# A change to a kernel

A Trainium2 kernel in raw Bass. Each change is traced through the code before it is run; then its result is given, and at the end why.

## The inputs

From the reference program:

~~~python
D_MODEL = 1024
BATCH = 1
SEQ = 256
DEPTH = 1
HEAD_DIM = 64
N_DIFF_HEADS = D_MODEL // 2 // (2 * HEAD_DIM)
DIFF_WIDTH = N_DIFF_HEADS * 2 * HEAD_DIM
N_DIL_HEADS = D_MODEL // 2 // HEAD_DIM
DIL_WIDTH = N_DIL_HEADS * HEAD_DIM
MIX_WIDTH = DIFF_WIDTH + DIL_WIDTH
DIL_PATTERNS = ((128, 1), (512, 4), (2048, 16))
N_BUCKETS = 32
REL_MAX_DIST = 1024
Q_BLOCK = 128
N_EXPERTS = 16
EC_K = 2
D_FF = 256 * ((8 * D_MODEL // 3 + 255) // 256)
NORM_EPS = 1e-6
SUBLN_EPS = 1e-5
NEG = -1e30
DEPTH_2 = 2
GRID_W = 64
CTX_LEN = 256
N_MIXERS = 3
ROPE_THETA = 10000.0
LN_EPS = 1e-5
RMS_EPS = 1e-6
D_FF_2 = 4 * D_MODEL
MLA_HEADS = 8
MLA_Q_RANK = 512
MLA_KV_RANK = 256
MLA_NOPE = 128
MLA_ROPE = 64
MLA_V = 128
NA_HEADS = 16
NA_HEAD_DIM = D_MODEL // NA_HEADS
NA_WIN_ROWS = 8
NA_WIN_COLS = 16
GQA_HEAD_DIM = 128
GQA_Q_HEADS = D_MODEL // GQA_HEAD_DIM
GQA_KV_HEADS = GQA_Q_HEADS // 4
GQA_GROUP = GQA_Q_HEADS // GQA_KV_HEADS
_drawn_inputs = setup_inputs
def setup_inputs(seed=0):
    out = dict(first_inputs(seed))
    for name, value in second_inputs(seed + 1).items():
        if name != "x":
            out[name + "_2"] = value
    return out
def setup_inputs(seed=0):
    import zlib
    import numpy as np
    out = dict(_drawn_inputs(seed))
    spreads = {}
    factors = {'lam_q1': 3.134,
     'lam_q2': 8.0,
     'subln_g': 4.225,
     'norm2_g': 3.586,
     'norm_f_g': 2.85,
     'mla_q_norm_2': 8.0,
     'mla_kv_norm_2': 8.0,
     'na_b_qkv_2': 8.0,
     'na_rpb_2': 8.0}
    for name, (base, spread) in spreads.items():
        noise = np.random.default_rng([zlib.crc32(name.encode()), seed]).standard_normal(out[name].shape)
        drawn = base * np.exp(spread * noise) if base else spread * noise
        out[name] = __import__('jax').numpy.asarray(drawn.astype(out[name].dtype))
    for name, factor in factors.items():
        out[name] = (out[name] * factor).astype(out[name].dtype)
    return out
~~~

## The kernel

This version passes the check below. Parts that the changes do not touch are left out, as marked.

~~~python
from contextlib import ExitStack
import numpy as np
import concourse.bass as bass
from concourse import mybir
F32 = mybir.dt.float32
ALU = mybir.AluOpType
ACT = mybir.ActivationFunctionType
AX = mybir.AxisListType
P = 128
D = 1024
KC = D // P
S = 256
NT = S // P
# ... lines 14 to 16 left out
N_IN = 3 * D
# ... lines 18 to 22 left out
MLA_HEADS, Q_RANK, KV_RANK, NOPE, ROPE = 8, 512, 256, 128, 64
# ... lines 24 to 32 left out
ADA_W = N_IN // 8
# ... lines 34 to 36 left out
V_ADA, V_N1, V_N2, V_C, V_SUB, V_QN, V_KVN, V_BQKV, V_LN, V_NF, V_ALL = 0, 96, 104, 112, 128, 129, 133, 135, 159, 223, 231
# ... lines 38 to 62 left out
class Steps:
    def __init__(self, sem, names):
        self.sem, self.names, self.done = sem, list(names), 0
    def __call__(self, name):
        assert self.names[self.done] == name, (self.names[self.done], name)
        self.done += 1
        return 1
    def at(self, name):
        return self.names.index(name) + 1
class Count:
    def __init__(self, sem):
        self.sem, self.n = sem, 0
    def take(self, k):
        self.n += k
        return self.n - k
class Job:
    def __init__(self, mms, evac, on, last_of=()):
        self.mms, self.evac, self.on, self.last_of = mms, evac, on, last_of
def build(nc, A):
    ctx = ExitStack()
    with nc.Block(no_gpsimd_drain=True) as block, ctx:
        def sem(name):
            return ctx.enter_context(nc.semaphore(name))
        def sb(name, shape, on=None):
            return (on or ctx).enter_context(nc.sbuf_tensor(name, [P] + list(shape), F32))
        ps = ctx.enter_context(nc.psum_tensor("ps", [P, 8, 512], F32))
# ... lines 89 to 92 left out
        modc = sb("modc", [2, 48, 2])
        small = sb("small", [64])
        zeros = sb("zeros", [P])
        cx = sb("cx", [NT, D])
        kTc = sb("kTc", [KC, S])
        kpeTc = sb("kpeTc", [S])
        vac = sb("vac", [NT, D])
# ... lines 100 to 103 left out
        slot_loaded = [sem(f"slot{i}_loaded") for i in range(SLOTS)]
        job_done = Count(sem("job_done"))
        job_act = Count(sem("job_act_evac"))
        job_dve = Count(sem("job_dve_evac"))
# ... lines 108 to 114 left out
        ada_done = Count(sem("ada_done"))
# ... lines 116 to 123 left out
        def plan(src, cols):
            n = len(pieces)
            pieces.append((src, cols))
            loads[n % SLOTS] += 1
            arrival[n] = 16 * loads[n % SLOTS]
            return n
        class Loop:
# ... lines 131 to 150 left out
            def feed(self, sp):
                assert fed[0] == self.n0 + SLOTS, (fed[0], self.n0)
                n = len(self.srcs)
                def load(m, i, after, turn):
# ... lines 155 to 159 left out
                    sp.wait_ge(s, turn * per + value)
# ... lines 161 to 169 left out
        def slot(n, cols):
            return ring[:, n % SLOTS, 0:cols]
# ... lines 172 to 186 left out
        class Run:
# ... lines 188 to 196 left out
            def out_of(self, eng, i):
                j = self.jobs[i]
                s = job_act if j.on == "act" else job_dve
                eng.wait_ge(s.sem, self.first[j.on] + self.pos[i])
            def finished(self, eng):
                for on, s in (("act", job_act), ("dve", job_dve)):
                    if self.count[on]:
                        eng.wait_ge(s.sem, self.first[on] + self.count[on])
            def pe(self, pe, lo=0, hi=None):
                seen = set()
                for i, j in list(enumerate(self.jobs))[lo:hi]:
                    if i >= len(self.banks):
                        self.out_of(pe, i - len(self.banks))
                    bank = ps[:, self.banks[i % len(self.banks)], :]
                    for (rows, lo, hi), lhsT, rhs, start, stop, tr, piece in j.mms:
                        if piece is not None and piece not in seen:
                            arrived(pe, piece)
                            seen.add(piece)
                        if tr:
                            last = nc.tensor.transpose(bank[0:rows, lo:hi], lhsT, rhs)
                        else:
                            last = nc.tensor.matmul(bank[0:rows, lo:hi], lhsT, rhs, start=start, stop=stop)
                    last.then_inc(job_done.sem, 1)
                    for piece in j.last_of:
                        released[piece] = (job_done.sem, self.base + i + 1)
            def ev(self, eng, on, lo=0, hi=None):
                for i, j in list(enumerate(self.jobs))[lo:hi]:
                    if j.on == on:
                        eng.wait_ge(job_done.sem, self.base + i + 1)
                        s = job_act if on == "act" else job_dve
                        j.evac(ps[:, self.banks[i % len(self.banks)], :]).then_inc(s.sem, 1)
        class Pass(Run):
            def __init__(self, jobs, banks, per, used=None):
                super().__init__(jobs, banks)
                self.per, self.used = per, used
            def part(self, i):
                w = 512 // self.per
                return ps[:, self.banks[i // self.per], w * (i % self.per):w * (i % self.per) + w]
            def pe(self, pe, free=None, beside=None, lo=0, hi=None):
                depth = len(self.jobs[0].mms)
                for k in range(depth)[lo:hi]:
                    if beside is not None:
                        beside(k)
                    for i, j in enumerate(self.jobs):
                        if k == 0 and free is not None:
                            free(pe, i)
                        _, lhsT, rhs, _, _, _, piece = j.mms[k]
                        if i == 0:
                            arrived(pe, piece)
                        last = nc.tensor.matmul(self.part(i), lhsT, rhs, start=(k == 0 and i % self.per == 0),
                                                stop=(k == depth - 1), skip_group_check=True)
                        if k == depth - 1:
                            last.then_inc(job_done.sem, 1)
                    if self.used is not None:
                        if k < depth - 1:
                            last.then_inc(self.used, 1)
                            released[piece] = (self.used, k + 1)
                        else:
                            released[piece] = (job_done.sem, self.base + len(self.jobs))
            def ev(self, eng, on):
                for i, j in enumerate(self.jobs):
                    if j.on == on:
                        eng.wait_ge(job_done.sem, self.base + (i // self.per + 1) * self.per)
                        j.evac(self.part(i)).then_inc((job_act if on == "act" else job_dve).sem, 1)
# ... lines 261 to 268 left out
            def pe(self, pe, normed):
                for t in range(NT):
                    normed(pe, t)
                    for c in range(KC):
                        last = nc.tensor.transpose(self.part(c)[:, t * P:t * P + P], self.y[:, t, c * P:(c + 1) * P], ident)
                        if t == NT - 1:
                            last.then_inc(job_done.sem, 1)
# ... lines 276 to 289 left out
        def turn(i, out, scale=None, bias=None, cols=None):
            if i % 2 == 0:
                return to_act(out, 1.0 if scale is None else scale, 0.0 if bias is None else bias, cols), "act"
            return to_dve(out, scale, bias, cols), "dve"
# ... lines 294 to 300 left out
        def vc(i):
            return vcol[:, i:i + 1]
        class Attention:
# ... lines 304 to 311 left out
            def finished(self, eng):
                eng.wait_ge(out_done.sem, self.b["o"] + len(self.units))
            def pe(self, pe):
                for _ in self.pe_units(pe):
                    pass
            def pe_units(self, pe):
# ... lines 318 to 335 left out
                def times_values(u):
                    nt, nk = self.units[u]["nt"], 4 // self.units[u]["nt"]
# ... lines 338 to 379 left out
            def dve_units(self, dve, own, tally):
# ... lines 381 to 388 left out
                def results(u):
# ... lines 390 to 392 left out
                    for t in range(unit["nt"]):
                        out = unit["out"](t)
                        o = 256 * (u % 2) + t * P
                        part = ps[:, self.bank + 3, o:o + out.shape[1]]
# ... lines 397 to 435 left out
            def finished(self, eng):
                eng.wait_ge(self.out, len(self.pairs))
# ... lines 438 to 520 left out
        class FirstAttention:
# ... lines 522 to 530 left out
            def finished(self, eng):
                eng.wait_ge(self.out, len(self.units))
# ... lines 533 to 595 left out
            def dve(self, dve):
                n = len(self.units)
                for u in range(n + 1):
# ... lines 599 to 617 left out
                    for b in range(2):
                        for t in range(NT):
                            part = self.probs[u % 3][:, b, t * S:t * S + S]
# ... lines 621 to 634 left out
        def link(dve, ins):
            dve_count[0] += 1
            ins.then_inc(dve_own, 1)
            dve.wait_ge(dve_own, dve_count[0])
        def view(tile, a, b):
            return tile[:, :, :].rearrange("p k s -> p (k s)")[:, 0:a * b].rearrange("p (a b) -> p a b", a=a)
        def rms_names(n):
            return [f"sq{i}" for i in range(n)] + ["sd"]
# ... lines 643 to 661 left out
        def ln_dve(dve, acts, dves, y, gain, shift, stats, which=""):
# ... lines 663 to 667 left out
            nc.vector.tensor_scalar(small[:, 40:42], var.rearrange("p t o -> p (t o)"), 1e-5, None, ALU.add)\
              .then_inc(dves.sem, dves("ln_var" + which))
            dve.wait_ge(acts.sem, acts.at("ln_sd" + which))
# ... lines 671 to 678 left out
            last.then_inc(dves.sem, dves("ln_done" + which))
# ... lines 680 to 706 left out
        def ln_act(act, acts, dves, which=""):
            act.wait_ge(dves.sem, dves.at("ln_var" + which))
            nc.scalar.activation(small[:, 42:44], small[:, 40:42], ACT.Sqrt).then_inc(acts.sem, acts("ln_sd" + which))
# ... lines 710 to 712 left out
        def plan_ada(layer, lo, hi):
            for i in range(lo, hi):
                half, k = divmod(i, KC)
                ada_ids[layer].append(plan(ada_w[layer, k * P:(k + 1) * P, half * N_IN:(half + 1) * N_IN], N_IN))
        def ada_piece(pe, layer, i, base, bank0, first=0, last_k=KC - 1):
            n = ada_ids[layer][i]
            k = i % KC
            arrived(pe, n)
            for b in range(8):
                j = b % 4
                last = nc.tensor.matmul(ps[32 * j:32 * j + 32, bank0 + b // 4, 0:ADA_W], scp[:, k, :],
                                        slot(n, N_IN)[:, ADA_W * b:ADA_W * b + ADA_W], start=(k == first), stop=(k == last_k))
            last.then_inc(ada_done.sem, 1)
            released[n] = (ada_done.sem, base + i + 1)
        def ada_jobs(layer, half, rows):
            jobs = []
            for b in range(2):
                chunk = 24 * half + 12 * b
                mms = [((P, P * c, P * c + P), rows[:, b, P * c:P * c + P], ident, True, True, True, None) for c in range(3)]
                def ev(bank, chunk=chunk):
                    src = bank[:, 0:ADA_W].rearrange("p (c j s) -> p j c s", c=3, j=4)[:, :, :, 0:2]
                    dst = modc[:, layer, chunk:chunk + 12, :].rearrange("p (j c) s -> p j c s", c=3)
                    add = vcol[:, V_ADA + 48 * layer + chunk:V_ADA + 48 * layer + chunk + 12]\
                        .rearrange("p (j c o) -> p j c o", c=3, o=1).to_broadcast([P, 4, 3, 2])
                    return nc.vector.tensor_tensor(dst, src, add, ALU.add)
                jobs.append(Job(mms, ev, "dve"))
            return jobs
# ... lines 740 to 743 left out
        plan_ada(0, 0, 2 * KC)
        w_out = A["w_out"].rearrange("l (k p) f -> l p k f", p=P)
        def plan_square(w, rows=3):
            where = {}
            for lo in range(0, KC, rows):
                hi = min(lo + rows, KC)
                n = plan(w[:, lo:hi, :], (hi - lo) * D)
                for k in range(lo, hi):
# ... lines 752 to 757 stand in the diff
        rows_loaded = sem("rows_loaded")
# ... lines 759 to 772 left out
        hT = sb("hT", [KC, S], first)
# ... lines 774 to 786 left out
        a1 = Steps(sem("p1_act"), ["sq0", "sd", "h1", "silu", "lam"])
        v1 = Steps(sem("p1_dve"), ["zeros", "var", "inv", "h0", "cols", "lamsum", "scp"])
# ... lines 789 to 800 left out
        def projections():
            jobs = []
            cols = [0, 512, 1536, 2048]
            for n in range(16):
                lo = cols[n // 4] + (n % 4) * P
                mms = [((P, 0, S), slot(id_in[k], N_IN)[:, lo:lo + P], hT[:, k, :], k == 0, k == KC - 1, False, id_in[k])
# ... lines 807 to 810 left out
        def value_jobs():
            jobs = []
            for n, lo in enumerate((1024, 2560)):
                for t in range(NT):
                    mms = [((P, 0, 512), hT[:, k, t * P:(t + 1) * P], slot(id_in[k], N_IN)[:, lo:lo + 512],
# ... lines 816 to 847 left out
        def _(sp):
# ... lines 849 to 852 left out
            sp.dma_start(cx[:, :, :], A["ctx_2"].rearrange("b (t p) d -> p (b t) d", p=P)).then_inc(cx_loaded, 16)
# ... lines 854 to 863 left out
        def _(act):
# ... lines 865 to 892 left out
            act.dma_start(w_r[:, :, :], A["w_router"].rearrange("l (k p) e -> p (l k) e", p=P)).then_inc(wr_loaded, 16)
# ... lines 894 to 938 left out
        for hh in range(DIFF_HEADS + DIL_HEADS // 2):
# ... lines 940 to 950 left out
            def evac(bank, hh=hh, diff=diff):
                if diff:
                    return nc.vector.tensor_copy(mix[:, :, P * hh:P * hh + P], bank.rearrange("p (t f) -> p t f", t=NT))
# ... lines 954 to 959 stand in the diff
            return nc.scalar.activation(row, src, ACT.Identity) if eng == "act" else nc.vector.tensor_copy(row, src)
        def fill(pe, i):
            if i == KC:
                pe.wait_ge(half0_out, 1)
            ada_piece(pe, 0, i, ada_base, 6)
        def between(act, u):
            if u == KC // 2:
                act.wait_ge(ada_done.sem, ada_base + KC)
                row_out(rows0[:, 0, :], 6, "act")
                row_out(rows0[:, 1, :], 7, "act").then_inc(half0_out, 1)
# ... lines 970 to 1000 left out
        def mla_sources():
            dq = A["mla_w_dq_2"].rearrange("l (k p) f -> p (l k) f", p=P)
            uq = A["mla_w_uq_2"].rearrange("l (k p) f -> p (l k) f", p=P)
# ... lines 1004 to 1007 left out
        def plan_mla(ids, *names):
            for name in names:
                if name == "o":
                    ids["o"] = plan_square(A["mla_w_o_2"].rearrange("l (k p) f -> p (l k) f", p=P))
                elif name in ("o0", "o1", "o2"):
                    lo = 3 * int(name[1])
                    hi = min(lo + 3, KC)
                    w = A["mla_w_o_2"].rearrange("l (k p) f -> p (l k) f", p=P)
                    n = plan(w[:, lo:hi, :], (hi - lo) * D)
                    ids.setdefault("o", {}).update({k: (n, k - lo) for k in range(lo, hi)})
                else:
                    ids[name] = [plan(*src) for src in mla_sources()[name]]
        GROUPS = D_FF2 // (2 * P)
        def mlp_piece(layer, w, g):
            if w == 1:
# ... lines 1023 to 1028 stand in the diff
        ids_c, moe_ids = {}, {}
        def plan_expert(e):
# ... lines 1031 to 1036 stand in the diff
        for d in range(2):
            for i in range(PIECES):
                pair_at[d, i] = len(pair_srcs)
                pair_srcs.append(lambda m, d=d, i=i: moe_piece(m * 2 + (LEAD + d), i))
                if i in MLP_AFTER:
                    w, g = MLP_AFTER[i]
                    pair_at[d, "mlp", i] = len(pair_srcs)
                    pair_srcs.append(lambda m, w=w, g=2 * d + g: mlp_piece(0, w, m * 4 + g))
        pairs = Loop(pair_srcs, PAIRS)
        AFTER_PAIRS = LEAD + 2 * PAIRS
        plan_expert(AFTER_PAIRS)
# ... lines 1048 to 1058 stand in the diff
        def plan_mlp(layer):
            return Loop([lambda m, w=w, g=g: mlp_piece(layer, w, m * TURN + g) for w, g in ORDER], GROUPS // TURN)
        mlp_x = plan_mlp(0)
        plan_ada(1, SPLIT, 16)
        w_qkv = A["na_w_qkv_2"]
        id_na = [[plan(w_qkv[0, 2 * i * P:2 * (i + 1) * P, D * which:D * (which + 1)].rearrange("(k p) f -> p k f", p=P), 2 * D)
                  for i in range(KC // 2)] for which in range(3)]
        id_nao = plan_square(A["na_w_o_2"].rearrange("l (k p) f -> p (l k) f", p=P), 2)
# ... lines 1067 to 1070 left out
        GATES = ((0, 2), (0, 5), (1, 2), (1, 5))
        def store_gate(eng, n):
            layer, which = GATES[n]
# ... lines 1074 to 1086 left out
        sq = view(kTc, 4, 512)[:, 0:2, :]
# ... lines 1088 to 1090 left out
        maskT = sb("maskT", [S], mid)
        top8 = sb("top8", [8], mid)
# ... lines 1093 to 1099 stand in the diff
                               scale=lambda c: scol[:, c:c + 1]))
        def out_jobs():
            jobs = []
            for t in range(NT):
                for half in range(2):
                    mms = [((P, 0, 512), hT[:, k, t * P:(t + 1) * P], sq_at(id_out, k, 512 * half, 512 * half + 512),
                            k == 0, k == KC - 1, False, id_out[k][0]) for k in range(KC)]
                    part = x[:, t, 512 * half:512 * half + 512]
# ... lines 1108 to 1110 left out
        run_o = Run(out_jobs(), (4, 5, 6, 7))
# ... lines 1112 to 1130 left out
        def _(pe):
            att1.finished(pe)
            pe.wait_ge(a2.sem, a2.at("row2"))
            pe.wait_ge(v2.sem, v2.at("row3"))
            run_ada.pe(pe)
            run_ada.finished(pe)
            pe.wait_ge(v2.sem, v2.at("sub"))
# ... lines 1138 to 1150 stand in the diff
            run_g.pe(pe)
        @block.sync
# ... lines 1153 to 1155 left out
        def _(act):
            act.wait_ge(ada_done.sem, ada_base + 16)
            row_out(rows0[:, 2, :], 6, "act").then_inc(a2.sem, a2("row2"))
            act.wait_ge(v2.sem, v2.at("subvar"))
            nc.scalar.activation(small[:, 32:40], small[:, 24:32], ACT.Sqrt).then_inc(a2.sem, a2("subsd"))
# ... lines 1161 to 1164 left out
            run_o.finished(act)
            rms_act(act, a2, v2, [x[:, t, :] for t in range(NT)], junk, 0)
            run_h2.ev(act, "act")
            act.wait_ge(v2.sem, v2.at("lmax"))
            for t in range(NT):
# ... lines 1170 to 1175 stand in the diff
            dve.wait_ge(ada_done.sem, ada_base + 16)
            att1.finished(dve)
            row_out(rows0[:, 3, :], 7, "dve").then_inc(v2.sem, v2("row3"))
            link(dve, nc.vector.tensor_tensor(sq[:, :, :], mix[:, :, 0:512], mix[:, :, 0:512], ALU.mult))
            link(dve, nc.vector.reduce_sum(small[:, 24:32], sq[:, :, :].rearrange("p t (h f) -> p (t h) f", f=P), AX.X))
            nc.vector.tensor_scalar(small[:, 24:32], small[:, 24:32], 1.0 / P, 1e-5, ALU.mult, ALU.add)\
# ... lines 1182 to 1184 left out
            dve.wait_ge(a2.sem, a2.at("subsd"))
# ... lines 1186 to 1193 left out
            for i in (1, 4):
                part = modc[:, 0, 8 * i:8 * i + 8, :]
# ... lines 1196 to 1209 left out
            dve.wait_ge(a2.sem, a2.at("ra"))
# ... lines 1211 to 1225 left out
            nc.vector.tensor_scalar(work[0:16, :], affT[0:16, :], -1.0, None, ALU.add).then_inc(v2.sem, v2("slot"))
# ... lines 1227 to 1230 left out
                slots = slotT[:, t, :].rearrange("p (e o) -> p e o", o=1).to_broadcast([P, N_EXPERTS, CAP])
                last = nc.vector.tensor_tensor(sel[:, t, 0:N_EXPERTS, :], slots, iota, ALU.is_equal)
# ... lines 1233 to 1238 stand in the diff
            y = streams[s]
            return transposes(KC, lambda t, c: y[:, t, c * P:(c + 1) * P], lambda c: dst[:, c, off:off + S],
                              scale=lambda c: mod(layer, which + 1, c, s), bias=lambda c: mod(layer, which, c, s))
        def gate_jobs(layer, which, s, gB, on=None):
            jobs = []
            for half in range(2):
                mms = [((P, c * P, c * P + P), mod(layer, which, 4 * half + c, s).to_broadcast([P, P]), ident,
# ... lines 1246 to 1257 left out
        def square_jobs(oT, where, s, gB):
            jobs = []
            for t in range(NT):
                for half in range(2):
                    mms = [((P, 0, 512), oT[:, k, t * P:(t + 1) * P], sq_at(where, k, 512 * half, 512 * half + 512),
                            k == 0, k == KC - 1, False, where[k][0]) for k in range(KC)]
                    part = streams[s][:, t, 512 * half:512 * half + 512]
# ... lines 1265 to 1268 left out
        class LatentAttention:
            def __init__(self, s, ids, buf, banks):
                self.s, self.buf = s, buf
                name = f"mla{s}"
                hT, qT, cq, ckv, kpe, cqT, ckvT, qpe, qpeT = (buf[k] for k in
                                                              ("hT", "qT", "cq", "ckv", "kpe", "cqT", "ckvT", "qpe", "qpeT"))
                kT, kpeT, va = (kTc, kpeTc, vac) if s else (buf["kT"], buf["kpeT"], buf["va"])
# ... lines 1276 to 1278 left out
                for t in range(NT):
                    mms = [((P, 0, Q_RANK), hT[:, k, t * P:(t + 1) * P],
# ... lines 1281 to 1285 left out
                for t in range(NT):
                    mms = [((P, 0, w), hT[:, k, t * P:(t + 1) * P], slot(ids["dkv"][0], KC * w)[:, k * w:(k + 1) * w],
# ... lines 1288 to 1296 left out
                def uq(k, lo, n):
# ... lines 1298 to 1302 left out
                for t in range(NT):
                    mms = [((P, 0, 512), cqT[:, k, t * P:(t + 1) * P], uq(k, 0, 0), k == 0, k == 3, False,
# ... lines 1305 to 1307 left out
                for hh in range(MLA_HEADS):
                    mms = [((P, 0, S), uq(k, hh * (NOPE + ROPE), NOPE), cqT[:, k, :], k == 0, k == 3, False,
# ... lines 1310 to 1314 left out
                for hh in range(MLA_HEADS):
                    mms = [((P, 0, S), slot(ids["ukv"][k], 2 * D)[:, 256 * hh:256 * hh + P], ckvT[:, k, :], k == 0, k == 1,
# ... lines 1317 to 1319 left out
                for t in range(NT):
                    for half in range(2):
                        def wv(k, half=half):
                            return slot(ids["ukv"][k], 2 * D).rearrange("p (h f) -> p h f", f=256)[:, 4 * half:4 * half + 4, P:256]
                        mms = [((P, 0, 512), ckvT[:, k, t * P:(t + 1) * P], wv(k), k == 0, k == 1, False, ids["ukv"][k])
# ... lines 1325 to 1329 left out
                self.a = Steps(sem(f"{name}_act"), rms_names(4))
                self.v = Steps(sem(f"{name}_dve"), ["var", "norms"] + ["rope_q"] * (s == 0))
# ... lines 1332 to 1443 left out
        buf = {"hT": hT, "qT": sb("c_qT", [KC, S], ex), "qpe": sb("c_qpe", [NT, 512], ex), "qpeT": sb("c_qpeT", [4, S], ex)}
        early_qpe = view(buf["qpe"], 1, D)[:, 0, :]
        w = NT * (KV_RANK + ROPE)
        buf["ckv"] = early_qpe[:, 0:w].rearrange("p (t f) -> p t f", t=NT)
        buf["kpe"] = early_qpe[:, w:w + NT * 2 * ROPE].rearrange("p (t f) -> p t f", t=NT)
        buf["ckvT"] = buf["qpeT"][:, 0:2, :]
        pair_buf = sb("c_cq", [4, 512], ex)
        buf["cq"] = pair_buf[:, 0:2, :]
        buf["cqT"] = pair_buf[:, 2:4, :].rearrange("p a b -> p (a b)").rearrange("p (k s) -> p k s", k=4)
        lnb = view(pair_buf, 2, D)
# ... lines 1454 to 1459 stand in the diff
        wo_used = sem("ctx_w_o_used")
# ... lines 1461 to 1466 stand in the diff
        UNITS = [(2, i) for i in (3, 6, 9, 12, 15)] + [(3, i) for i in (2, 5, 8)]
# ... lines 1468 to 1474 left out
        def expert_pe(pe, e, piece, used, between):
# ... lines 1476 to 1495 left out
            for i in range(2 * KC, PIECES):
# ... lines 1497 to 1505 left out
                for half in range(2):
                    for c in range(c0, min(c0 + 3, FCH)):
# ... lines 1508 to 1512 left out
                        last = nc.tensor.matmul(ps[32 * j:32 * j + 32, 1 - half, :], hgT[:, at:at + 32],
                                                w[:, (c - c0) * D + 512 * half:(c - c0) * D + 512 * half + 512],
# ... lines 1515 to 1520 stand in the diff
                        nc.tensor.matmul(ps[:, 3, lo:hi], lhsT, rhs, start=start, stop=stop)
# ... lines 1522 to 1534 left out
        def expert_act(act, e, beside=None):
            act.wait_ge(moe_used, e * PIECES + 2 * KC)
            nc.scalar.activation(eg[:, 0:512], ps[:, 0, :], ACT.Exp, scale=-1.0).then_inc(e_exp, 1)
            nc.scalar.activation(eg[:, 512:768], ps[:, 2, 0:256], ACT.Exp, scale=-1.0).then_inc(e_exp, 1)
            act.wait_ge(e_tr, e + 1)
            nc.scalar.activation(hgT[:, 0:512], ps[:, 3, :], ACT.Identity).then_inc(e_trA, 1)
            if beside:
                beside(act)
            act.wait_ge(moe_used, e * PIECES + PIECES)
            nc.scalar.activation(ye[:, 0:512], ps[:, 1, :], ACT.Identity).then_inc(e_yA, 1)
        def expert_dve(dve, e, beside=None):
            for n, (lo, hi, gate, up) in enumerate(((0, 512, ps[:, 0, :], ps[:, 1, :]),
                                                    (512, 768, ps[:, 2, 0:256], ps[:, 2, 256:512]))):
                part = eg[:, lo:hi]
                dve.wait_ge(e_exp, e * 2 + (n + 1))
                nc.vector.tensor_scalar(part, part, 1.0, None, ALU.add).then_inc(e_own, 1)
                dve.wait_ge(e_own, e * 6 + (3 * n + 1))
                nc.vector.reciprocal(part, part).then_inc(e_own, 1)
                dve.wait_ge(e_own, e * 6 + (3 * n + 2))
                nc.vector.tensor_tensor(part, gate, part, ALU.mult).then_inc(e_own, 1)
                dve.wait_ge(e_own, e * 6 + (3 * n + 3))
                nc.vector.tensor_tensor(part, up, part, ALU.mult).then_inc(e_h, 1)
# ... lines 1557 to 1566 left out
            for t in range(NT):
                last = nc.vector.tensor_tensor(x[:, t, :], ps[:, 2 * t:2 * t + 2, :].rearrange("p b f -> p (b f)"),
                                               x[:, t, :], ALU.add)
            last.then_inc(e_add, 1)
        @block.tensor
        def _(pe):
            def attention_front(pe):
                lat.run_q.finished(pe)
                yield from lat.att.pe_units(pe)
            units = attention_front(pe)
# ... lines 1577 to 1583 stand in the diff
                    lat.pe_down(pe, 0, NT)
                elif at == (0, 12):
                    lat.pe_down(pe, NT)
                elif at == (1, 1):
                    lat.pe_norm(pe)
                elif at == (1, 3):
                    lat.pe_q(pe)
                elif at == (1, 10):
# ... lines 1592 to 1610 left out
                elif at == (5, 2):
                    run_wo.finished(pe)
                    pe.wait_ge(cv.sem, cv.at("ln_done"))
# ... lines 1614 to 1620 left out
            def straight(e):
                def piece(i):
# ... lines 1623 to 1629 left out
            with pe.Fori(0, PAIRS) as m:
                for d in range(2):
                    def piece(i):
# ... lines 1633 to 1685 left out
        def _(act):
# ... lines 1687 to 1706 left out
            act.wait_ge(cv.sem, cv.at("ln_done"))
            load_ln(act, 2, 0, lnb)
            run_g2.ev(act, "act")
            run_mT.ev(act, "act")
            expert_act(act, 5)
            with act.Fori(0, PAIRS) as m:
                for d in range(2):
                    for g in range(2):
                        act.wait_ge(c_used, m * 8 + (4 * d + 2 * g + 1))
# ... lines 1716 to 1727 stand in the diff
            lat.run_uq.ev(dve, "dve")
            lat.run_ukv.ev(dve, "dve")
            expert_dve(dve, 1)
            lat.run_q.ev(dve, "dve")
            units = lat.att.dve_units(dve, dve_own, dve_count)
            for at in UNITS:
                if at == (3, 2):
                    expert_dve(dve, 2)
# ... lines 1736 to 1750 left out
            with dve.Fori(0, PAIRS) as m:
                for d in range(2):
# ... lines 1753 to 1756 left out
                    expert_dve(dve, m * 2 + (LEAD + d))
            dve.wait_ge(c_used, 8 * PAIRS)
            run_g2.finished(dve)
            for t in range(NT):
                for half in range(2):
                    last = gated(ps[:, CB[2 * t + half], :], cx[:, t, 512 * half:512 * half + 512],
                                 gB[:, 512 * half:512 * half + 512])
# ... lines 1764 to 1771 stand in the diff
        second = ExitStack()
        gB = sb("gB", [D], second)
        lnb = sb("lnb", [2, D], second)
        stats = sb("stats", [NT, 14], second)
        ada_rows = sb("ada_rows", [2, ADA_W], second)
        fold = sb("fold", [2, KC], second)
        af, vf = Steps(sem("pf_act"), rms_names(NT)), Steps(sem("pf_dve"), ["var", "x0", "x1"])
        @block.scalar
        def _(act):
            act.wait_ge(e_add, N_EXPERTS + 1)
            act.dma_start(lnb[:, 0, :], A["norm_f_g"].partition_broadcast(P)).then_inc(ln_loaded.sem, 16)
# ... lines 1783 to 1795 left out
        def mixer_end(name, layer, s, att, o, oT, where, before=None, beside=None, lnb_free=None):
            pre, act_pre, dve_post = before or ([], None, None)
# ... lines 1798 to 1800 left out
            a, v = Steps(sem(f"{name}_act"), ["pre", "ln_sd0", "ln_sd1"]), Steps(sem(f"{name}_dve"), ln_names())
# ... lines 1802 to 1852 left out
        def mlp(name, layer, s, loop, banks_free, input_normed, prefetch=None, beside=None, tail=None, finish=None):
            st = ExitStack()
            hT = sb(f"{name}_hT", [KC, S], st)
# ... lines 1856 to 1859 left out
            a, v = Steps(sem(f"{name}_act"), ["ln_sd0", "ln_sd1"]), Steps(sem(f"{name}_dve"), ["gain"] + ln_names())
# ... lines 1861 to 1982 left out
        buf = {k: sb(f"x_{k}", shape, st) for k, shape in
               {"hT": [KC, S], "qT": [MLA_HEADS, S], "cq": [NT, Q_RANK], "ckv": [NT, KV_RANK + ROPE], "kpe": [NT, 2 * ROPE],
# ... lines 1985 to 2004 stand in the diff
        @block.sync
        def _(sp):
            feed(sp)
            rpb = A["na_rpb_2"]
# ... lines 2009 to 2017 left out
        def _(dve):
# ... lines 2019 to 2033 stand in the diff
                self.rows_out = sem("ada_rows_out")
            def pe_sum(self, pe):
                for i in range(KC, SPLIT):
                    ada_piece(pe, 1, i, ada1_base, 0, 0, SPLIT - KC - 1)
            def pe_rest(self, pe):
                for i in range(SPLIT, 2 * KC):
                    ada_piece(pe, 1, i, ada1_base, 2, SPLIT - KC)
            def dve_rest(self, dve):
                dve.wait_ge(ada_done.sem, ada1_base + 2 * KC)
                dve.wait_ge(self.rows_out, 1)
                for b in range(2):
                    row = self.rows[:, b, :]
                    last = nc.vector.tensor_tensor(row, ps[:, 2 + b, 0:ADA_W], row, ALU.add)
                last.then_inc(self.rows_out, 1)
            def act(self, act):
                act.wait_ge(ada_done.sem, ada1_base + SPLIT)
                row_out(self.rows[:, 0, :], 0, "act")
# ... lines 2051 to 2057 stand in the diff
        window_loaded = sem("na_window_loaded")
        def load_window(act):
# ... lines 2060 to 2067 left out
        class BiasTables:
            def __init__(self):
                self.cleared, self.ready = sem("na_zeros"), sem("na_tables")
            def pool(self, pool):
                banks_free(pool)
                pool.wait_ge(ada_done.sem, ada1_base + 2 * KC)
# ... lines 2074 to 2077 left out
                for head in range(NA_HEADS):
# ... lines 2079 to 2082 left out
                    last = nc.gpsimd.tensor_tensor(table, win, mask, ALU.add)
                last.then_inc(self.ready, 1)
        tables = BiasTables()
        normed = mlp("mlp_x", 0, 0, mlp_x, banks_free, normed, load_window, second_half, tables)
        @block.gpsimd
        def _(pool):
            tables.pool(pool)
# ... lines 2090 to 2101 stand in the diff
        jobs = []
        def na_w(which, k, lo, n):
            piece = slot(id_na[which][k // 2], 2 * D)
            return piece[:, (k % 2) * D + lo:(k % 2) * D + lo + n]
        for n in range(KC):
            mms = [((P, 0, S), na_w(0, k, n * P, P), hT2[:, k, S:2 * S], k == 0, k == KC - 1, False,
                    id_na[0][k // 2]) for k in range(KC)]
            def ev(bank, n=n):
# ... lines 2110 to 2120 stand in the diff
                def ev(bank, t=t, half=half):
                    return nc.vector.tensor_tensor(va(t)[:, 512 * half:512 * half + 512], bank,
                                                   vb[:, 512 * half:512 * half + 512], ALU.add)
                jobs.append(Job(mms, ev, "dve", id_na[2] if (t, half) == (3, 1) else ()))
# ... lines 2125 to 2132 stand in the diff
            run_n.pe(pe)
        @block.sync
        def _(sp):
            feed(sp)
        @block.scalar
        def _(act):
# ... lines 2139 to 2150 stand in the diff
            for t in range(NT):
                last = ln_gain(dve, x, t)
            last.then_inc(na_gain, 1)
            dve.wait_ge(na_loaded, 16)
            run_n.ev(dve, "dve")
            run_n.finished(dve)
            one_plus(dve, 4)
        flat = hT2[:, :, :].rearrange("p k s -> p (k s)")
# ... lines 2159 to 2162 left out
        for j in range(KC):
            for t in range(NT):
# ... lines 2165 to 2168 left out
                units.append({"scores": [(b, 0, 512, qT[HD * b:HD * b + HD, j, t * P:(t + 1) * P],
                                          kT[HD * b:HD * b + HD, j, :], True, True) for b in range(2)], "table": table})
            def values(bank, turned, j=j):
                return [(bank[32 * q:32 * q + 32, :], va(c)[:, P * j + 32 * q:P * j + 32 * q + 32], turned[:, q // 2, c, :],
                         c == 0, c == 3) for c in range(4) for q in range(4)]
            pairs_na.append({"values": values})
        att = PairAttention("na", units, pairs_na, probs, probsT, lambda j, bank: nc.vector.tensor_copy(oT[:, j, :], bank))
# ... lines 2176 to 2181 stand in the diff
            run_n.finished(sp)
            store_gate(sp, 2)
# ... lines 2184 to 2199 left out
        def finish(dve, t):
            link(dve, nc.vector.tensor_tensor(x[:, t, :], x[:, t, :], lnb[:, 0, :], ALU.mult))
            nc.vector.tensor_tensor(x[:, t, :], x[:, t, :], lnb[:, 1, :], ALU.add).then_inc(out_ready, 1)
# ... lines 2203 to 2231 left out
~~~

## The check

Each version is built for the chip and then run in the instruction-level simulator with its race detector on. The run must end, and the outputs must be finite and agree with the reference within bounds. A version can fail by a data race, a semaphore race, a deadlock, NaN or inf, wrong values, a read of memory that it has not written, or a refusal by the build. The simulator fills memory that was never written with NaN and refuses most reads of bytes that still belong to an earlier tile.

## Change 1, to the kernel above

~~~diff
--- before.py
+++ after.py
@@ -752,6 +752,7 @@
                     where[k] = (n, k - lo)
             return where
         id_out = plan_square(w_out[0])
+        plan_ada(1, 0, KC)
         def sq_at(where, k, lo, hi):
             n, r = where[k]
             return slot(n, SLOT)[:, r * D + lo:r * D + hi]
@@ -954,6 +955,7 @@
                 return nc.vector.tensor_copy(hT[:, hh, :], bank)
             units.append({"qk": qk, "lam": small[:, 60:61] if diff else None, "table": table, "values": values, "evac": evac})
         ada_base = ada_done.take(16)
+        ada1_base = ada_done.take(2 * KC)
         rows0 = view(vac, 4, ADA_W)
         def row_out(row, bank, eng):
             src = ps[:, bank, 0:ADA_W]
@@ -1023,6 +1025,8 @@
                 return A["mlp_w1_2"][layer].rearrange("(k p) f -> p k f", p=P)[:, :, bass.ds(g * (2 * P), 2 * P)], KC * 2 * P
             return A["mlp_w2_2"][layer, bass.ds(g * (2 * P), 2 * P), :].rearrange("(k p) f -> p k f", p=P), 2 * D
         LEAD, PAIRS = 6, GROUPS // 4
+        KEYS_AFTER = {(14, 11): "nk0", (14, 14): "nk1", (14, 17): "nk2", (14, 20): "nk3"}
+        VALUES_AFTER = {(15, 2): "nv0", (15, 5): "nv1", (15, 8): "nv2", (15, 11): "nv3"}
         CTX_AFTER = {(0, 8): ("dq",), (0, 12): ("dkv",), (1, 3): ("uq",), (1, 10): ("ukv",),
                      (4, 2): ("o0",), (4, 6): ("o1",), (4, 10): ("o2",)}
         MLP_AFTER = {2: (1, 0), 6: (2, 0), 9: (1, 1), 13: (2, 1)}
@@ -1031,6 +1035,12 @@
             for i in range(PIECES):
                 moe_ids[e, i] = plan(*moe_piece(e, i))
                 plan_mla(ids_c, *CTX_AFTER.get((e, i), ()))
+                for after, which in ((KEYS_AFTER, 1), (VALUES_AFTER, 2)):
+                    if (e, i) in after:
+                        name = after[e, i]
+                        r = int(name[2])
+                        ids_c[name] = plan(A["na_w_qkv_2"][0, 2 * r * P:2 * (r + 1) * P, D * which:D * (which + 1)]
+                                           .rearrange("(k p) f -> p k f", p=P), 2 * D)
         for e in range(LEAD):
             plan_expert(e)
         pair_srcs, pair_at = [], {}
@@ -1048,11 +1058,7 @@
         FINAL = AFTER_PAIRS + 1
         plan_expert(FINAL)
         ids_x = {}
-        plan_mla(ids_x, "dq", "dkv")
-        plan_ada(1, 0, 5)
-        plan_mla(ids_x, "uq", "ukv")
-        plan_ada(1, 5, 8)
-        plan_mla(ids_x, "o")
+        plan_mla(ids_x, "dq", "dkv", "uq", "ukv", "o")
         plan_ada(1, 8, SPLIT)
         TURN = 4
         ORDER = [(1, 0), (1, 1), (1, 2), (1, 3), (2, 0), (2, 1), (2, 2), (2, 3)]
@@ -1093,7 +1099,7 @@
         slotT = sb("slotT", [NT, 16], mid)
         junk = view(kTc, 2, D)[:, 1, :]
         scol = sb("scol", [8], mid)
-        a2 = Steps(sem("p2_act"), ["row2", "subsd"] + rms_names(NT) + ["ra"])
+        a2 = Steps(sem("p2_act"), ["row2", "subsd"] + rms_names(NT) + ["ra", "rows1"])
         v2 = Steps(sem("p2_dve"), ["row3", "subvar", "sub", "mod", "var", "h", "lmax", "aff", "slot", "sel"])
         run_ada = Run(ada_jobs(0, 0, rows0[:, 0:2, :]) + ada_jobs(0, 1, rows0[:, 2:4, :]))
         run_m = Run(transposes(DIFF_HEADS, lambda t, c: mix[:, t, c * P:(c + 1) * P], lambda c: hT[:, c, :],
@@ -1138,13 +1144,20 @@
             run_m.pe(pe)
             run_m.finished(pe)
             run_o.pe(pe)
+            run_o.out_of(pe, 0)
+            run_o.out_of(pe, 1)
+            for i in range(3):
+                ada_piece(pe, 1, i, ada1_base, 4)
             pe.wait_ge(v2.sem, v2.at("h"))
             run_h2.pe(pe)
             run_h2.finished(pe)
             pe.wait_ge(wr_loaded, 16)
             run_r.pe(pe)
+            ada_piece(pe, 1, 3, ada1_base, 4)
             pe.wait_ge(v2.sem, v2.at("aff"))
             run_at.pe(pe)
+            for i in range(4, KC):
+                ada_piece(pe, 1, i, ada1_base, 4)
             pe.wait_ge(v2.sem, v2.at("slot"))
             run_st.pe(pe)
             pe.wait_ge(v2.sem, v2.at("sel"))
@@ -1170,6 +1183,9 @@
                 last = nc.scalar.activation(aff[:, t, :], lg[:, t, :], ACT.Exp, bias=small[:, 50 + t:51 + t],
                                             accum_out=small[:, 52 + t:53 + t])
             last.then_inc(a2.sem, a2("ra"))
+            act.wait_ge(ada_done.sem, ada1_base + KC)
+            row_out(rows0[:, 0, :], 4, "act")
+            row_out(rows0[:, 1, :], 5, "act").then_inc(a2.sem, a2("rows1"))
             run_g.ev(act, "act")
         @block.vector
         def _(dve):
@@ -1233,6 +1249,9 @@
             last.then_inc(v2.sem, v2("sel"))
             run_g.ev(dve, "dve")
         mid.close()
+        def one_plus(dve, i):
+            part = modc[:, 1, 8 * i:8 * i + 8, :]
+            link(dve, nc.vector.tensor_scalar(part, part, 1.0, None, ALU.add))
         ln_loaded = Count(sem("ln_loaded"))
         streams = (x, cx)
         def modulated(layer, which, s, dst, off=0):
@@ -1454,6 +1473,7 @@
         gB = view(buf["qpe"], 1, D)[:, 0, :]
         m_relu, m_h1 = view(buf["qT"], 4, 512)[:, 0:2, :], view(buf["qT"], 4, 512)[:, 2:4, :]
         CB = (4, 5, 6, 7)
+        run_ada1 = Run(ada_jobs(1, 0, rows0[:, 0:2, :]), (6, 7))
         lat = LatentAttention(1, ids_c, buf, CB)
         run_g1 = Run(gate_jobs(0, 2, 1, gB), CB)
         run_oT = Run(transposes(KC, lambda t, c: lat.o[:, t, c * P:(c + 1) * P], lambda c: buf["qT"][:, c, :]), CB)
@@ -1461,6 +1481,31 @@
         run_wo = Pass(square_jobs(buf["qT"], ids_c["o"], 1, gB), CB, 1, wo_used)
         run_g2 = Run(gate_jobs(0, 5, 1, gB), CB)
         run_mT = Run(modulated(0, 3, 1, buf["hT"]), CB)
+        nk_used, nv_used = sem("ctx_na_k_used"), sem("ctx_na_v_used")
+        kc_stored, vb_loaded = sem("ctx_na_k_stored"), sem("ctx_na_vb_loaded")
+        kc_dram = nc.dram_tensor("ctx_na_k", [P, KC * S], F32).ap()
+        vbc = lnb[:, 0, :]
+        run_nc = Run(modulated(1, 0, 1, buf["hT"]), CB)
+        def ctx_w(name, k, lo, n):
+            piece = slot(ids_c[name + str(k // 2)], 2 * D)
+            return piece[:, (k % 2) * D + lo:(k % 2) * D + lo + n]
+        jobs = []
+        for n in range(KC):
+            mms = [((P, 0, S), ctx_w("nk", k, n * P, P), buf["hT"][:, k, :], k == 0, k == KC - 1, False, ids_c[f"nk{k // 2}"])
+                   for k in range(KC)]
+            ev, on = turn(n // 2, buf["qT"][:, n, :], None, vc(V_BQKV + KC + n))
+            jobs.append(Job(mms, ev, on))
+        run_nk = Pass(jobs, CB, 2, nk_used)
+        jobs = []
+        for t in range(NT):
+            for half in range(2):
+                mms = [((P, 0, 512), buf["hT"][:, k, t * P:(t + 1) * P], ctx_w("nv", k, 512 * half, 512), k == 0, k == KC - 1,
+                        False, ids_c[f"nv{k // 2}"]) for k in range(KC)]
+                def ev(bank, t=t, half=half):
+                    part = slice(512 * half, 512 * half + 512)
+                    return nc.vector.tensor_tensor(cx[:, t, part], bank, vbc[:, part], ALU.add)
+                jobs.append(Job(mms, ev, "dve"))
+        run_nv = Pass(jobs, CB, 1, nv_used)
         ca = Steps(sem("ctx_act"), ["ln_sd", "ln_sd2"])
         cv = Steps(sem("ctx_dve"), ["ln_var", "ln_done", "ln_var2", "ln_done2"])
         moe_used = sem("moe_piece_used")
@@ -1515,6 +1560,7 @@
                                                 start=(c < 4), stop=(c >= FCH - 4))
                 last.then_inc(moe_used, 1)
                 used(i)
+                between(i)
                 if i == 2 * KC + 1:
                     pe.wait_ge(weighed_ready, e + 1)
                     for (_, lo, hi), lhsT, rhs, start, stop, _, _ in gather_mms(lambda t: chosen[:, t, :], 0):
@@ -1577,7 +1623,21 @@
             run_g.finished(pe)
             def context(e, i):
                 at = (e, i)
-                if at == (0, 6):
+                if at == (0, 3):
+                    pe.wait_ge(a2.sem, a2.at("rows1"))
+                    run_ada1.pe(pe)
+                elif at == (14, 9):
+                    pe.wait_ge(cv.sem, cv.at("ln_done2"))
+                    run_nc.pe(pe)
+                elif at in KEYS_AFTER:
+                    run_nc.finished(pe)
+                    r = int(KEYS_AFTER[at][2])
+                    run_nk.pe(pe, lo=2 * r, hi=2 * r + 2)
+                elif at in VALUES_AFTER:
+                    run_nk.finished(pe)
+                    r = int(VALUES_AFTER[at][2])
+                    run_nv.pe(pe, lo=2 * r, hi=2 * r + 2)
+                elif at == (0, 6):
                     pe.wait_ge(cx_loaded, 16)
                     lat.run_t.pe(pe)
                 elif at == (0, 8):
@@ -1716,12 +1776,21 @@
                         nc.scalar.activation(m_relu[:, g, :], ps[:, 3, :], ACT.Relu).then_inc(c_relu, 1)
                     expert_act(act, m * 2 + (LEAD + d))
             ln_act(act, ca, cv, "2")
-            expert_act(act, AFTER_PAIRS)
+            act.wait_ge(cv.sem, cv.at("ln_done2"))
+            act.dma_start(vbc, A["na_b_qkv_2"][0:1, 2 * D:3 * D].partition_broadcast(P)
+                          .rearrange("q o d -> q (o d)")).then_inc(vb_loaded, 16)
+            run_nc.ev(act, "act")
+            expert_act(act, AFTER_PAIRS, lambda act: run_nk.ev(act, "act"))
+            run_nk.finished(act)
+            act.dma_start(kc_dram, buf["qT"][:, :, :].rearrange("p k s -> p (k s)")).then_inc(kc_stored, 16)
             expert_act(act, FINAL)
         @block.vector
         def _(dve):
             nc.vector.memset(small[:, 61:62], 0.0).then_inc(e_add, 1)
             nc.vector.memset(small[:, 62:63], 0.0).then_inc(xe_ready, 1)
+            run_ada1.ev(dve, "dve")
+            run_ada1.finished(dve)
+            one_plus(dve, 1)
             lat.dve_first(dve)
             expert_dve(dve, 0, lat.dve_norm)
             lat.run_c.ev(dve, "dve")
@@ -1764,8 +1833,11 @@
             link(dve, last)
             dve.wait_ge(ln_loaded.sem, 64)
             ln_dve(dve, ca, cv, cx, lnb[:, 0, :], lnb[:, 1, :], stats, "2")
-            expert_dve(dve, AFTER_PAIRS)
-            expert_dve(dve, FINAL)
+            run_nc.ev(dve, "dve")
+            expert_dve(dve, AFTER_PAIRS, lambda dve: run_nk.ev(dve, "dve"))
+            dve.wait_ge(vb_loaded, 16)
+            run_nv.ev(dve, "dve")
+            expert_dve(dve, FINAL, lambda dve: dve.wait_ge(kc_stored, 16))
         ex.close()
         keep.close()
         first.close()
@@ -1985,20 +2057,15 @@
                 "cqT": [4, S], "ckvT": [2, S], "qpe": [NT, 512], "qpeT": [4, S], "kT": [KC, S], "kpeT": [S],
                 "va": [NT, D]}.items()}
         lat = LatentAttention(0, ids_x, buf, (0, 1, 2, 3))
-        ada1_base = ada_done.take(2 * KC)
         rpb_rows = nc.dram_tensor("rpb_rows", [GRID_W, NA_HEADS * RPB_N], F32).ap()
         rpb_stored = sem("rpb_rows_stored")
         @block.tensor
         def _(pe):
             lat.run_t.pe(pe, lambda pe, t: pe.wait_ge(vf.sem, vf.at(f"x{t}")))
             lat.pe_down(pe)
-            for i in range(5):
-                ada_piece(pe, 1, i, ada1_base, 4)
             lat.pe_norm(pe)
             lat.pe_q(pe)
             lat.pe_kv(pe)
-            for i in range(5, KC):
-                ada_piece(pe, 1, i, ada1_base, 4)
             lat.pe_turned(pe)
             lat.run_q.finished(pe)
             lat.att.pe(pe)
@@ -2019,15 +2086,6 @@
             lat.dve_down(dve)
             lat.dve_up(dve)
             lat.att.dve(dve, dve_own, dve_count)
-        rows1 = view(buf["qpe"], 2, ADA_W)
-        def act_pre(act):
-            act.wait_ge(ada_done.sem, ada1_base + KC)
-            lat.run_q.finished(act)
-            row_out(rows1[:, 0, :], 4, "act")
-            return row_out(rows1[:, 1, :], 5, "act")
-        def one_plus(dve, i):
-            part = modc[:, 1, 8 * i:8 * i + 8, :]
-            link(dve, nc.vector.tensor_scalar(part, part, 1.0, None, ALU.add))
         class SecondHalf:
             def __init__(self):
                 self.rows = ada_rows
@@ -2051,7 +2109,7 @@
                 row_out(self.rows[:, 1, :], 1, "act").then_inc(self.rows_out, 1)
         second_half = SecondHalf()
         banks_free, normed = mixer_end("mla0_end", 0, 0, lat.att, lat.o, buf["qT"], ids_x["o"],
-                                       (ada_jobs(1, 0, rows1), act_pre, lambda dve: one_plus(dve, 1)), second_half)
+                                       None, second_half)
         st.close()
         window_st = ExitStack()
         naw = sb("na_window", [NA_HEADS, NA_WIN], window_st)
@@ -2090,12 +2148,11 @@
         st = ExitStack()
         kT = sb("na_kT", [KC, 2 * S], st)
         va_x = sb("na_v", [NT, D], st)
-        va = lambda t: (vac if t < NT else va_x)[:, t % NT, :]
+        va = lambda t: (cx if t < NT else va_x)[:, t % NT, :]
         hT2 = sb("na_hT", [KC, 2 * S], st)
         qT = kTc
         vb = gB
-        na_loaded = sem("na_loaded")
-        run_tc = Run(modulated(1, 0, 1, hT2, 0), (0, 1))
+        na_loaded, kc_loaded = sem("na_loaded"), sem("ctx_na_k_loaded")
         run_tx = Turned(x, lambda c: hT2[:, c, S:2 * S], lambda c: fold[:, 0, c:c + 1], lambda c: fold[:, 1, c:c + 1])
         na_gain = sem("na_gain")
         na_lnb = ln_loaded.n
@@ -2110,11 +2167,11 @@
                 return nc.vector.tensor_scalar(qT[:, n, :], bank[:, 0:S], vc(V_BQKV + n), HD ** -0.5, ALU.add, ALU.mult)
             jobs.append(Job(mms, ev, "dve", id_na[0] if n == KC - 1 else ()))
         for n in range(KC):
-            mms = [((P, 0, 2 * S), na_w(1, k, n * P, P), hT2[:, k, :], k == 0, k == KC - 1,
+            mms = [((P, 0, S), na_w(1, k, n * P, P), hT2[:, k, S:2 * S], k == 0, k == KC - 1,
                     False, id_na[1][k // 2]) for k in range(KC)]
-            ev, on = turn(n, kT[:, n, :], None, vc(V_BQKV + KC + n))
+            ev, on = turn(n, kT[:, n, S:2 * S], None, vc(V_BQKV + KC + n), S)
             jobs.append(Job(mms, ev, on, id_na[1] if n == KC - 1 else ()))
-        for t in range(2 * NT):
+        for t in range(NT, 2 * NT):
             for half in range(2):
                 mms = [((P, 0, 512), hT2[:, k, t * P:(t + 1) * P], na_w(2, k, 512 * half, 512), k == 0, k == KC - 1, False,
                         id_na[2][k // 2]) for k in range(KC)]
@@ -2125,8 +2182,6 @@
         run_n = Run(jobs + ada_jobs(1, 1, ada_rows), (4, 5, 6, 7, 0, 1, 2, 3))
         @block.tensor
         def _(pe):
-            run_tc.pe(pe)
-            run_tc.finished(pe)
             pe.wait_ge(second_half.rows_out, 2)
             run_tx.pe(pe, normed)
             run_tx.finished(pe)
@@ -2139,12 +2194,11 @@
             normed(act, 1)
             act.dma_start(vb[:, :], A["na_b_qkv_2"][0:1, 2 * D:3 * D].partition_broadcast(P)
                           .rearrange("q o d -> q (o d)")).then_inc(na_loaded, 16)
-            run_tc.ev(act, "act")
+            act.dma_start(kT[:, :, 0:S], kc_dram.rearrange("p (k s) -> p k s", k=KC)).then_inc(kc_loaded, 16)
             run_tx.ev(act, "act")
             run_n.ev(act, "act")
         @block.vector
         def _(dve):
-            run_tc.ev(dve, "dve")
             run_tx.ev(dve, "dve")
             run_tx.finished(dve)
             dve.wait_ge(ln_loaded.sem, na_lnb)
@@ -2176,6 +2230,7 @@
         @block.tensor
         def _(pe):
             run_n.finished(pe)
+            pe.wait_ge(kc_loaded, 16)
             att.pe(pe)
         @block.sync
         def _(sp):
~~~

### Trace

1. Hunks in diff order.
 - `plan_ada(1, 0, KC)` goes right after `id_out`; `ada1_base = ada_done.take(2 * KC)` moves up.
 - `KEYS_AFTER` and `VALUES_AFTER` plan eight 2*D pieces, nk0-3 in expert 14 and nv0-3 in expert 15. The x plans lose their ada pieces.
 - a2 gains "rows1". Phase 2 PE runs ada pieces 0-7 of layer 1 into banks 4, 5; ACT copies them to `rows0` (in vac).
 - `one_plus` moves up. New runs: `run_ada1` (banks 6, 7), `run_nc`, `run_nk`, `run_nv` (CB = 4-7). New: five semaphores, DRAM `kc_dram`, and `vbc` in lnb.
 - `between(i)` is added to the down-projection loop. `context`, ACT and DVE get the new work.
 - The x mixer loses ada pieces, `rows1`, `act_pre` and its `before`.
 - NA: `va` uses cx; `run_tc` goes; K and V jobs cover x only; kT[:, :, 0:S] comes by DMA; PE waits `kc_loaded`.

2. Plan order against use. The order is id_out, then ada 0-7, then experts. Phase 2 PE executes `run_o`, pieces 0-2, 3, then 4-7, in plan order. Each release is `(ada_done.sem, base + i + 1)`. With ada_base 0 and ada1_base 16, piece 0 gives 17 and piece 7 gives 24. `act.wait_ge(ada_done.sem, ada1_base + KC)` waits for 24. The second half later gives 25 to 32, so the count stays monotone.

3. Banks 4, 5 in phase 2. `run_o` has four jobs in banks 4, 5, 6, 7. `run_o.out_of(pe, 0)` and `(pe, 1)` wait for the evacuations of exactly banks 4 and 5. Piece 0 starts each bank and quadrant once: b = 0..3 quadrants of bank 4, b = 4..7 of bank 5. Start is only at k == 0, stop at k == 7. Could run_h2, run_r, run_at, run_st or run_g share a bank with this open sum? Their bank lists are in lines left out, so the printed code names no overlap.

4. `rows0` reuse. ACT rewrites rows0[:, 0:2] after `run_ada` transposed the old rows. ACT has waited for "lmax", which follows router matmuls that PE issued after `run_ada.finished(pe)`. The overwrite is ordered. PE at (0, 3) waits `a2.at("rows1")` and transposes. Context values reach vac only after (1, 10), so the rows are read first.

5. `run_ada1` order. It is constructed after run_g and before the context `lat`, so its job_done base precedes lat.run_t. PE runs it at (0, 3), lat.run_t at (0, 6). DVE evacuates it first, then `finished`, then `one_plus(dve, 1)`. The Trainium skill warns that program order alone does not make a DVE read-after-write safe; the job_dve wait supplies the order here. Chunks 0-23 of layer 1 are written and columns 8-15 get +1.

6. Expert numbers. GROUPS = 4096/256 = 16, PAIRS = 4, AFTER_PAIRS = 14, FINAL = 15. D_FF = 2816, FCH = 22, so down pieces number 8 and PIECES = 24. Keys at i = 17 and 20 need calls in the down loop; the added `between(i)` gives them. It follows `used(i)`, matching the plan order (14, 17), nk2. The old context entries all have i < 16, so nothing runs twice. MLP_AFTER keys stop at 13.

7. `run_nc`. PE at (14, 9) waits "ln_done2", by which time DVE has read CB in `gated` and finished cx. ACT waits the same step before its DMA into lnb, so the LN operands are no longer needed. Both engines call `run_nc.ev` before expert 14's evacuation. PE can reach piece 9 without these, since the gate and up banks are the only targets up to piece 15. Is there a cycle? No, on these lines.

8. `run_nk` by hand. r = 0: k = 0, 1; r = 3: k = 6, 7. Eight jobs, two per bank, 256 columns each. k = 0 starts only even i; job 1 then finds clear bits and overwrites. Evacuation waits for both jobs of a bank, and `turn(n // 2, ...)` puts both halves on one engine. `run_nc.finished(pe)` frees the banks. The pass has count 7 on nk_used plus a last release by job_done.

9. Does `run_nk.ev` block expert 14? On ACT `beside` follows the hgT copy, so PE can go through pieces 16-20. On DVE the call is in lines 1557 to 1566, left out. If it stood before DVE's part of hgT, whether PE could still reach (14, 20) would rest on lines left out. No printed line puts it there; that risk remains.

10. Keys store. `run_nk.finished(act)` waits for both engines' evacuations before the DMA reads qT. The shared m_relu/m_h1 storage was last read by context MLP matmuls before "ln_done2". DVE waits `kc_stored` 16 in FINAL, and following phases wait `e_add` N_EXPERTS + 1. That orders the x buffers over qT, and the later DRAM load.

11. Values. PE at (15, 2) has `run_nk.finished`. `run_nv` uses four banks, one job each. DVE waits vb_loaded, then writes cx, which PE last read in run_nc, already finished. DVE does this before expert 15's work; PE needs only pieces 0-11 to reach r = 3, and expert 14 is complete on DVE. No cycle appears.

12. Removed `before`. `Steps` for mixer_end still lists "pre", and with `before=None` the default tuple is taken. If "pre" were never called, the assertion would fire at "ln_sd0". The body is left out, while the signature explicitly provides the None case. The removed wait on run_q in `act_pre` guarded only `rows1` over qpe, also removed.

13. NA indices. Q and K use hT2[:, k, S:2*S]; V uses t = 2, 3, thus columns 256 to 511. Columns 0-255 have no projection reader. The K turn passes cols S, so 256 columns go to kT[S:2S]. `last_of` at (3, 1) is still reached. Values c = 0, 1 read cx, c = 2, 3 va_x.

14. kT DMA. It is issued after `normed(act, 1)`, hence after the x MLP whose buffers occupied that space. It writes 0:S, the evacuations S:2*S, disjoint. PE waits `kc_loaded` 16 before attention. The layout is n-major by S on both sides. gB has its own tensor, and `vb` is unchanged.

15. Weighing. No printed line yields a fault. The riskiest access is the context key path through qT and DRAM, closed by `run_nk.finished(act)`, `kc_stored` and `kc_loaded`. Residual risk sits in unseen bank lists, the DVE `beside` position and the "pre" step. The forecast is a pass.

Verdict before the run: it passes the check (chance of passing: 73 in 100).

### Result

The version failed with a data race.

~~~text
PsumBankConflict: PSUM bank conflict (core 0): PE WRITE(ps) and the earlier DVE READ(ps) both use PSUM bank 6, partitions 0-31, and nothing orders them: the earlier instruction is DVE instruction #204 and engine PE is only synchronized with DVE instructions through #203.
Prior Instruction I-5810 : DVE TensorTensor wait:S[job_done]>=56 out=[dt.float32@modc_set+96:[[192, 128], [1, 24]]] in=[dt.float32@ps_set+3072:[[4096, 128], [32, 4], [128, 3], [1, 2]], dt.float32@vcol_set+48:[[232, 128], [1, 12], [0, 2]]] op=AluOpType.add  update:S[job_dve_evac]++1
Current Instruction I-1494 :  PE Matmult out=[dt.float32@ps_set+3072:[[4096, 128], [1, 128]]] in=[dt.float32@cst_set:[[800, 128], [1, 128]], dt.float32@cx_set+256:[[2048, 128], [1, 128]]] start_tensor_calc=True stop_tensor_calc=True is_transpose=True tile_size=(128, 128) tile_position=(0, 0) 
~~~

## Trying a fix

The earlier access is the DVE `TensorTensor` at `modc_set+96`, layer 1 chunk 0: the first `run_ada1` evacuation, reading `ps_set+3072`, which is 6 * 512, bank 6. The current access is PE's transpose from `cx_set+256`, columns 256 to 383 of `cx`, thus chunk 2 of `lat.run_t`, whose third bank in `CB` is 6 too. PE is synchronized with DVE only through #203; the read is #204. The change added `run_ada1` on banks (6, 7) at (0, 3), but the (0, 6) branch still waits only for `cx_loaded`. Step 5 ordered DVE after PE and never PE after DVE. PE needs the evacuations of both banks before `lat.run_t`. Waiting at (0, 6) supplies that at the first reuse. The later new passes on `CB` already have `run_nc.finished(pe)` and `run_nk.finished(pe)`.

~~~diff
--- before.py
+++ after.py
@@ -1639,4 +1639,5 @@
                     run_nv.pe(pe, lo=2 * r, hi=2 * r + 2)
                 elif at == (0, 6):
+                    run_ada1.finished(pe)
                     pe.wait_ge(cx_loaded, 16)
                     lat.run_t.pe(pe)
~~~

`run_ada1.finished(pe)` waits for both DVE evacuations, so banks 6 and 7 are free before `lat.run_t` writes them. DVE runs `run_ada1.ev` right after two memsets and needs only the transposes of (0, 3), so no cycle arises, and no count or space total changes. The remaining risk is a later fault hidden by this one, chiefly the new load into `kT`, the stores from `qT`, or a left-out bank list. Chance of passing: 80 in 100.

The patched version passed the check.

The run confirms that one wait before `lat.run_t` clears the reported conflict and that the check finds no further fault; the patched version was not run on a chip. The patch cures the fault. It orders slightly more than the shared banks need: `lat.run_t` jobs for banks 4 and 5 now also wait for banks 6 and 7. The wait could stand right after `run_ada1.pe(pe)` at `(0, 3)`, holding the expert pieces between as well.

## Why change 1 failed

The rule that two engines must be ordered per bank and quadrant comes from the Trainium skill's PSUM page. `Run.pe` calls `out_of` only when `i >= len(self.banks)`, and only for jobs of its own run, so a run's first trip over banks shared with an earlier run needs a wait from outside. Before the change `run_g.finished(pe)` stood ahead of the context work. By that page an overlap on a chip raises `PSUM_COLLISION` and can spoil the read.

The trace in hindsight. Step 5 went wrong: it took "DVE evacuates it first, then `finished`" as enough. That `run_ada1.finished(dve)` holds DVE for its own `one_plus`; it never holds PE. The step checked the job_done base and the same-engine dependency, but not who frees the banks for PE's next writer.

The step itself names both places, (0, 3) and (0, 6), and step 1 lists banks 6, 7 beside CB = 4-7; comparing them with the waits of the `(0, 6)` branch would have pointed to the gap. Part of `expert_pe`, which runs between the two places, is left out; the report settles that no wait there covers the read. Step 15 carries the oversight on with "No printed line yields a fault". Step 8 did close this same handover for `run_nc` into `run_nk`, so the needed pattern was in view.

Of the closing doubts, those on the DVE `beside` position and the "pre" step, like those on unseen bank lists, touch lines that stand unchanged in the patched version, and none of them failed there.

To carry over. When a new PSUM run is inserted between two existing ones, compare bank lists and, where a bank and quadrant are shared, find the wait on the writing engine that covers, directly or through a later signal, the evacuation of the run before it; a `finished` on the evacuating engine does not serve by itself, and a run's own bank recycling does not cover its first trip.
